# A change to a kernel

A Trainium2 kernel in Tile. Each change is traced through the code before it is run; then its result is given, and at the end why.

## The inputs

From the reference program:

~~~python
D_MODEL = 1024
BATCH = 1
SEQ = 2048
DEPTH = 1
GRID_W = 64
MEM_TOKENS = 256
MLSTM_HEADS = 4
MLSTM_QK_DIM = 64
MLSTM_V_DIM = 128
MLSTM_CHUNK = 64
MLSTM_CONV = 5
NA_HEADS = 8
NA_HEAD_DIM = 32
NA_WIN_ROWS = 8
NA_WIN_COLS = 16
MEM_HEADS = 4
MEM_HEAD_DIM = 64
N_BRANCH = 3
D_FF = 4 * D_MODEL
EPS = 1e-6
MLSTM_QK_W = MLSTM_HEADS * MLSTM_QK_DIM
MLSTM_V_W = MLSTM_HEADS * MLSTM_V_DIM
NA_W = NA_HEADS * NA_HEAD_DIM
MEM_W = MEM_HEADS * MEM_HEAD_DIM
IN_SPLITS = (2 * MLSTM_QK_W, MLSTM_V_W, MLSTM_V_W, 2 * MLSTM_HEADS, 2 * MLSTM_HEADS,
             3 * NA_W, MEM_W, N_BRANCH * D_MODEL)
D_IN = sum(IN_SPLITS)
kernel_name = 'hybrid_mlstm_natten_memxattn_block'
_drawn_inputs = setup_inputs
def setup_inputs(seed: int = 0) -> dict:
    key = jax.random.key(seed)
    ks = jax.random.split(key, 24)
    nrm = lambda k, shape, scale: jax.random.normal(k, shape, jnp.float32) * scale
    gain = lambda k, shape: 1.0 + 0.1 * jax.random.normal(k, shape, jnp.float32)
    L = DEPTH
    f_bias = (jnp.linspace(3.0, 6.0, MLSTM_HEADS, dtype=jnp.float32)[None, None, :]
              + nrm(ks[8], (L, 2, MLSTM_HEADS), 0.1))
    return {
        'x': nrm(ks[0], (BATCH, SEQ, D_MODEL), 1.0),
        'mem': nrm(ks[1], (BATCH, MEM_TOKENS, D_MODEL), 1.0),
        'g_mix': gain(ks[2], (L, D_MODEL)),
        'w_in': nrm(ks[3], (L, D_MODEL, D_IN), D_MODEL ** -0.5),
        'conv_w': nrm(ks[4], (L, MLSTM_CONV, 2 * MLSTM_QK_W), MLSTM_CONV ** -0.5),
        'conv_b': nrm(ks[5], (L, 2 * MLSTM_QK_W), 0.02),
        'b_igate': nrm(ks[6], (L, 2, MLSTM_HEADS), 0.1),
        'b_fgate': f_bias,
        'g_mlstm': gain(ks[7], (L, MLSTM_V_W)),
        'w_proj_mlstm': nrm(ks[9], (L, MLSTM_V_W, D_MODEL), MLSTM_V_W ** -0.5),
        'g_na_q': gain(ks[10], (L, NA_HEAD_DIM)),
        'g_na_k': gain(ks[11], (L, NA_HEAD_DIM)),
        'rpb': nrm(ks[12], (L, NA_HEADS, 2 * NA_WIN_ROWS - 1, 2 * NA_WIN_COLS - 1), 0.1),
        'w_proj_na': nrm(ks[13], (L, NA_W, D_MODEL), NA_W ** -0.5),
        'g_mem': gain(ks[14], (L, D_MODEL)),
        'w_mem_kv': nrm(ks[15], (L, D_MODEL, 2 * MEM_W), D_MODEL ** -0.5),
        'g_mem_q': gain(ks[16], (L, MEM_HEAD_DIM)),
        'g_mem_k': gain(ks[17], (L, MEM_HEAD_DIM)),
        'w_proj_mem': nrm(ks[18], (L, MEM_W, D_MODEL), MEM_W ** -0.5),
        'w_out': nrm(ks[19], (L, D_MODEL, D_MODEL), D_MODEL ** -0.5),
        'g_ffn': gain(ks[20], (L, D_MODEL)),
        'w_up': nrm(ks[21], (L, D_MODEL, D_FF), D_MODEL ** -0.5),
        'w_down': nrm(ks[22], (L, D_FF, D_MODEL), D_FF ** -0.5),
    }
def setup_inputs(seed=0):
    import zlib
    import numpy as np
    out = dict(_drawn_inputs(seed))
    spreads = {}
    factors = {'conv_b': 32.004,
     'b_igate': 64.0,
     'g_na_q': 6.629,
     'g_na_k': 6.582,
     'rpb': 28.737,
     'g_mem': 6.754,
     'g_mem_q': 8.0,
     'g_mem_k': 8.0,
     'g_mlstm': 7.255}
    for name, (base, spread) in spreads.items():
        noise = np.random.default_rng([zlib.crc32(name.encode()), seed]).standard_normal(out[name].shape)
        drawn = base * np.exp(spread * noise) if base else spread * noise
        out[name] = __import__('jax').numpy.asarray(drawn.astype(out[name].dtype))
    for name, factor in factors.items():
        out[name] = (out[name] * factor).astype(out[name].dtype)
    return out
~~~

## The kernel

This version passes the check below. Parts that the changes do not touch are left out, as marked.

~~~python
import numpy as np
import concourse.bass as bass
from concourse import mybir
F32 = mybir.dt.float32
F32R = mybir.dt.float32r
BF16 = mybir.dt.bfloat16
AF = mybir.ActivationFunctionType
ALU = mybir.AluOpType
AX = mybir.AxisListType
PSUM = bass.MemoryType.PSUM
DRAM = bass.MemoryType.DRAM
D = 1024
S = 2048
TB = 512
NB = S // TB
EPS = 1e-6
# ... lines 17 to 28 stand in the diff
    def ps(self, tag, shape=(128, 512)):
        self.n += 1
# ... lines 31 to 45 stand in the diff
        self.n += 1
        raw = self.p_w.tile([128, 2, 512], F32, name=f"wr_{self.n}", tag="wraw", bufs=2)
        nc.sync.dma_start(raw, src.rearrange("(k p) n -> p k n", p=128))
        w = self.p_w.tile([128, 2, 2, 512], F32R, name=f"ws_{self.n}", tag="wsp", bufs=6)
# ... lines 50 to 57 stand in the diff
        mm(out, lhs[0], rhs[1], start=False, stop=False)
        mm(out, lhs[1], rhs[0], start=False, stop=last)
    def run(self):
        tc = self.tc
        with tc.tile_pool(name="c", bufs=1) as self.p_c, \
             tc.tile_pool(name="dr", bufs=1, space=DRAM) as self.p_d, \
             tc.tile_pool(name="ps", bufs=1, space=PSUM) as self.p_ps_, \
             tc.tile_pool(name="w", bufs=1) as self.p_w, \
             tc.tile_pool(name="s2", bufs=14) as self.p_s2:
# ... lines 67 to 69 left out
            with tc.tile_pool(name="h", bufs=1) as self.p_h:
# ... lines 71 to 73 left out
                with tc.tile_pool(name="ml", bufs=1) as self.p_ml:
# ... lines 75 to 81 left out
    def debug(self):
        for k, ap in self.a.items():
            if k.startswith("dbg_"):
                src = self.scr[k[4:]]
                if isinstance(src, list):
# ... lines 87 to 90 left out
    def consts(self):
        nc, a = self.nc, self.a
        ct = lambda name, shape, dt=F32: self.p_c.tile(shape, dt, name=name)
        self.ident = ct("ident", [128, 128])
# ... lines 95 to 101 stand in the diff
    def scratch(self):
        d = lambda name, shape, dt=F32: self.p_d.tile(shape, dt, name=name)
        self.scr = dict(
            qk=d("s_qk", [128, 4, S]),
            v=[d(f"s_v{b}", [TB, 512]) for b in range(NB)],
            og=[d(f"s_o{b}", [TB, 512]) for b in range(NB)],
            gate=[d(f"s_g{b}", [24, 128, TB]) for b in range(NB)],
            qs=d("s_qs", [96, 8, 2, 8, 128]),
            ks=d("s_ks", [96, 8, S]),
            vna=d("s_vna", [S, 256]),
            hf=[d(f"s_hf{c}", [128, 512]) for c in range(S // 128)],
            hna=d("s_hna", [128, 2, 2, S]),
            hmem=d("s_hmem", [128, 2, 2, S]),
            x2=[d(f"s_x2{b}", [TB, D]) for b in range(NB)],
            ig=d("s_ig", [8, S]),
# ... lines 117 to 135 stand in the diff
        for t, src in enumerate(srcs):
            xt = src()
            ss = self.small(1)
# ... lines 139 to 142 left out
            nc.vector.scalar_tensor_tensor(xh, xt, r, gbc, ALU.mult, ALU.mult)
            for g in range(2):
                p = self.ps("tr", (128, 4, 128))
# ... lines 146 to 150 left out
                nc.scalar.activation(hi, p, AF.Copy)
                nc.vector.tensor_tensor(lo, p, hi.bitcast(F32), ALU.subtract)
# ... lines 153 to 159 left out
    def phase_1(self):
# ... lines 161 to 180 left out
        nc.vector.tensor_scalar(self.gna[:, 0:1], gna[:, 0:1], 32 ** -0.5, None, ALU.mult)
        nc.vector.tensor_copy(self.gna[:, 1:2], gna[:, 1:2])
        self.mem_setup()
        for b in range(NB):
            self.block_a(b)
        self.drain()
    def wsrc(self, w, c0, rows=range(4)):
        return [w[q * 256:(q + 1) * 256, c0:c0 + 512] for q in rows]
    def lhs_tok(self, hT, k, t):
        sl = slice(t * 128, (t + 1) * 128)
        return hT[:, 0, k, sl], hT[:, 1, k, sl]
    def tok_group(self, lhsT, w, t):
        p = self.ps("mm")
        for k in range(8):
            wq, kk = w[k // 2], k % 2
            self.mm3(p, self.lhs_tok(lhsT, k, t), (wq[:, 0, kk], wq[:, 1, kk]), k == 0, k == 7)
        return p
    def ch_group(self, w, c, rhs, ks=range(8)):
        p = self.ps("mm")
        cs = slice(c * 128, (c + 1) * 128)
        for k in ks:
            wq, kk = w[k // 2], k % 2
            self.mm3(p, (wq[:, 0, kk, cs], wq[:, 1, kk, cs]), (rhs[:, 0, k], rhs[:, 1, k]), k == ks[0], k == ks[-1])
        return p
    def block_a(self, b):
# ... lines 206 to 220 stand in the diff
        s = self.s2([128, 512])
# ... lines 222 to 280 stand in the diff
        last = b == NB - 1
        n = TB + 2 if last else TB
        self.n += 1
        z = self.p_a.tile([128, TB + 6], F32, name=f"cz_{self.n}", tag="cz", bufs=2)
        nc.vector.tensor_copy(z[:, 0:4], self.halo[:, c])
        nc.scalar.activation(z[:, 4:4 + TB], p, AF.Copy)
# ... lines 287 to 291 left out
        nc.vector.tensor_scalar(y, z[:, 0:n], self.cw[:, c, 0:1], self.cw[:, c, 5:6], ALU.mult, ALU.add)
        for k in range(1, 5):
            nc.vector.scalar_tensor_tensor(y, z[:, k:k + n], self.cw[:, c, k:k + 1], y, ALU.mult, ALU.add)
        th = self.p_a.tile([128, TB + 2], F32, name=f"ct_{self.n}", tag="cy", bufs=3)[:, :n]
        nc.scalar.activation(th, y, AF.Tanh, scale=8.0 if c < 2 else 1.0)
        nc.vector.scalar_tensor_tensor(y, th, 1.0, y, ALU.add, ALU.mult)
        j0 = 2 if b == 0 else 0
        t0 = b * TB - 2
        nc.sync.dma_start(self.scr["qk"][:, c, t0 + j0:t0 + n], y[:, j0:n])
    def ml_consts(self):
        nc, p = self.nc, self.p_ml
        t = lambda name, shape, dt=F32: p.tile(shape, dt, name=name)
        self.mask = []
        for d in range(2):
# ... lines 306 to 310 left out
            self.mask.append(m)
# ... lines 312 to 319 left out
                                pattern=[[-1, 4], [0, 128]], channel_multiplier=1)
        self.ep = t("ep", [4, 2, 2, 64])
        nc.vector.memset(self.ep, 0.0)
        nc.gpsimd.affine_select(out=self.ep, in_=self.ep, compare_op=ALU.not_equal, fill=1.0, base=0,
                                pattern=[[-2, 2], [-1, 2], [0, 64]], channel_multiplier=1)
        self.rd = []
        for i in range(3):
            r = t(f"rd{i}", [36, 4, 128])
            nc.vector.memset(r, 0.0)
            nc.vector.tensor_copy(r[32:36], self.bd)
            self.rd.append(r)
        self.nrd = 0
        self.at = []
        for i in range(2):
            r = t(f"at{i}", [36, TB])
            nc.vector.memset(r, 0.0)
            nc.vector.memset(r[0:4], 1.0)
            self.at.append(r)
        self.nat = 0
        self.carry = [None, None]
        self.rows = {}
        self.state = [None, None]
        self.gml = t("gml", [128, 512])
        raw = self.s2([128, 512])
        nc.sync.dma_start(raw, self.a["g_mlstm"])
        nc.vector.tensor_scalar(self.gml, raw, 0.5, None, ALU.mult)
    def row(self, tag, shape=(36, TB), bufs=2):
        self.n += 1
        return self.p_ml.tile(list(shape), F32, name=f"{tag}_{self.n}", tag=tag, bufs=bufs)
    def ml_logsig(self):
        nc = self.nc
        view = lambda ap: ap.rearrange("r (s t) -> (r s) t", t=128)
        f, e, u, l = [self.s2([128, 128]) for _ in range(4)]
        nc.sync.dma_start(f, view(self.scr["fg"]))
        nc.scalar.activation(e, f, AF.Abs)
        nc.scalar.activation(e, e, AF.Exp, scale=-1.0)
        nc.vector.tensor_scalar(u, e, 1.0, None, ALU.add)
        nc.scalar.activation(l, u, AF.Ln)
        nc.vector.scalar_tensor_tensor(u, u, -1.0, e, ALU.add, ALU.subtract)
        nc.scalar.activation(e, l, AF.Exp, scale=-1.0)
        nc.vector.tensor_tensor(u, u, e, ALU.mult)
        nc.vector.tensor_tensor(l, l, u, ALU.subtract)
        nc.vector.scalar_tensor_tensor(l, f, 0.0, l, ALU.min, ALU.subtract)
        nc.sync.dma_start(view(self.scr["lf"]), l)
    def ml_block(self, d, b):
        nc = self.nc
        ig = self.row("r_i", (4, TB))
        lf = self.row("r_f", (4, TB))
        nc.sync.dma_start(ig, self.scr["ig"][4 * d:4 * d + 4, b * TB:(b + 1) * TB])
        nc.sync.dma_start(lf, self.scr["lf"][4 * d:4 * d + 4, b * TB:(b + 1) * TB])
# ... lines 370 to 383 stand in the diff
        bs = self.row("r_b", (4, TB), bufs=1)
        nc.vector.tensor_tensor_scan(rev(bs), self.reset, rev(lf), 0.0, ALU.mult, ALU.add)
        m = self.row("r_m", (4, TB + 1), bufs=2)
        cm, ce = (m[:, 1:], m[:, 0:1]) if d == 0 else (m[:, :TB], m[:, TB:])
        if self.carry[d] is None:
            nc.vector.memset(ce, NEG)
        else:
            nc.vector.tensor_copy(ce, self.carry[d])
        nc.vector.tensor_tensor_scan(rev(cm), rev(lf), rev(ig), ce, ALU.add, ALU.max)
        self.carry[d] = m[:, TB:] if d == 0 else m[:, 0:1]
        at = self.at[self.nat % 2]
        self.nat += 1
        nc.vector.tensor_tensor(at[32:36], ig, bs, ALU.subtract)
        r = self.row("r_r", (4, TB))
        nc.vector.tensor_tensor(r, bs, cm, ALU.subtract)
        w = self.row("r_w", (4, TB), bufs=1)
        ms = (m[:, 0:TB] if d == 0 else m[:, 1:]).rearrange("p (c t) -> p c t", t=128)
        ms = ms[:, :, 0:1] if d == 0 else ms[:, :, 127:128]
# ... lines 402 to 408 stand in the diff
            nc.scalar.activation(wb[:, j], p, AF.Copy)
        p = self.ps("mx", (128, 4, 128))
        for c in range(4):
            nc.tensor.transpose(p[:, c, 0:4], cm[:, c * 128:(c + 1) * 128], self.ident[0:4, 0:4])
# ... lines 413 to 419 stand in the diff
        first = c == (0 if d == 0 else 15)
        final = c == (15 if d == 0 else 0)
        tl = 127 if d == 0 else 0
        R = self.rows[d, b]
        qk = self.s2([128, 4, 128])
        nc.sync.dma_start(qk, self.scr["qk"][:, :, c * 128:(c + 1) * 128])
        v1 = self.p_ml.tile([128, 4, 129], F32, name=f"v1_{d}_{c}", tag="v1", bufs=2)
        nc.gpsimd.memset(v1[:, :, 128:129], 1.0)
        nc.sync.dma_start(v1[:, :, 0:128], self.scr["v"][b][cs].rearrange("t (h e) -> t h e", h=4))
        rd = self.rd[self.nrd % 3]
        self.nrd += 1
        nc.gpsimd.tensor_tensor(rd[0:4], self.bd, R["r"][:, cs].unsqueeze(1).to_broadcast([4, 4, 128]), ALU.mult)
        yield
        pd = self.ps("mx", (128, 4, 128))
        nc.tensor.matmul(pd, R["at"][:, cs], rd, start=True, stop=False)
        nc.tensor.matmul(pd, self.identb, self.mask[d], start=False, stop=True)
        de = self.s2([128, 4, 128])
        nc.scalar.activation(de, pd, AF.Exp)
        pt = self.s2([128, 4, 128])
        par = lambda x, i: x.rearrange("p (a b) t -> p a b t", b=2)[:, :, i]
        for i in range(2):
            psc = self.ps("mx", (128, 2, 128))
            hp = slice(i * 64, i * 64 + 64)
            for j in range(2):
                nc.tensor.matmul(psc[:, j], qk[hp, 2 + j], qk[hp, j], start=True, stop=True)
            nc.vector.tensor_tensor(par(pt, i), psc, par(de, i), ALU.mult)
        yield
        if not final:
            pk = self.ps("mx", (128, 4, 64))
            for j in range(2):
                nc.tensor.transpose(pk.rearrange("p a b -> p (a b)")[:, j * 128:(j + 1) * 128], qk[:, 2 + j], self.ident)
            kw = self.row("kw", (128, 4, 64))
            nc.vector.tensor_tensor(kw, pk, de[:, :, tl:tl + 1].to_broadcast([128, 4, 64]), ALU.mult)
        if not first:
            qw = self.row("qw", (128, 2, 128))
            nc.gpsimd.tensor_tensor(qw, qk[:, 0:2], R["wb"][:, :, cs], ALU.mult)
        yield
        C = self.state[d]
        pn = [self.ps("mx", (128, 2, 129)) for _ in range(2)]
        for h in range(4):
            hp = slice((h % 2) * 64, (h % 2) * 64 + 64)
            o = pn[h % 2][:, h // 2]
            nc.tensor.matmul(o, pt[:, h], v1[:, h], start=True, stop=first)
            if not first:
                nc.tensor.matmul(o, qw[hp, h // 2], C[hp, h // 2], start=False, stop=True)
        if not final:
            pu = self.ps("mx", (128, 2, 129))
            for h in range(4):
                hp = slice((h % 2) * 64, (h % 2) * 64 + 64)
                nc.tensor.matmul(pu[hp, h // 2], kw[:, h], v1[:, h], start=True, stop=True)
            Cn = self.row("C%d" % d, (128, 2, 129))
            for j in range(2):
                if first:
                    nc.vector.tensor_copy(Cn[:, j], pu[:, j])
                else:
                    nc.vector.scalar_tensor_tensor(Cn[:, j], C[:, j], R["wb"][:, j, cc * 128 + tl:cc * 128 + tl + 1],
                                                   pu[:, j], ALU.mult, ALU.add)
            self.state[d] = Cn
        den = self.small(4)
        for j in range(2):
            nc.scalar.activation(den[:, j::2], pn[j][:, :, 128], AF.Abs)
        nc.vector.tensor_tensor(den, den, R["em"][:, cc], ALU.max)
        rec = self.small(4)
        nc.vector.reciprocal(rec, den)
        h = self.s2([128, 4, 128])
# ... lines 485 to 491 stand in the diff
        yield
        hf = self.s2([128, 4, 128])
        nc.sync.dma_start(hf, self.scr["hf"][c].rearrange("t (h e) -> t h e", h=4))
        og = self.s2([128, 512])
        nc.sync.dma_start(og, self.scr["og"][b][cs])
        nc.vector.tensor_tensor(h, h, hf, ALU.add)
        nc.gpsimd.tensor_tensor(hf, h, h, ALU.mult)
        ss = self.small(4)
        nc.vector.tensor_reduce(ss, hf, AX.X, ALU.add)
        rs = self.rstd(ss, 128)
        nc.vector.scalar_tensor_tensor(og, og, 1.0, self.gml, ALU.add, ALU.mult)
        nc.vector.tensor_tensor(h, h, rs.unsqueeze(2).to_broadcast([128, 4, 128]), ALU.mult)
        h2 = h.rearrange("p a b -> p (a b)")
        nc.vector.tensor_tensor(h2, h2, og, ALU.mult)
        yield
# ... lines 507 to 514 stand in the diff
        z = self.s2([128, 16, 32])
        nc.scalar.activation(z.rearrange("p a b -> p (a b)"), p, AF.Copy)
        sq = self.s2([128, 16, 32])
        nc.gpsimd.tensor_tensor(sq, z, z, ALU.mult)
        ss = self.small(16)
        nc.vector.tensor_reduce(ss, sq, AX.X, ALU.add)
        r = self.rstd(ss, 32)
        yield
        t0 = b * TB + t * 128
        for qk in range(2):
            for hg in range(2):
                i0 = qk * 8 + hg * 4
                zn = self.p_a.tile([128, 4, 3, 32], F32, name=f"zn{self.n}_{i0}_{t}_{b}", tag="zn", bufs=2)
                for h in range(4):
                    i = i0 + h
                    nc.vector.tensor_scalar(zn[:, h], z[:, i].unsqueeze(1).to_broadcast([128, 3, 32]), r[:, i:i + 1], None, ALU.mult)
                pt = self.ps("tr", (128, 4, 128))
                for h in range(4):
                    nc.tensor.transpose(pt[0:96, h], zn[:, h].rearrange("p a b -> p (a b)"), self.ident)
                st = self.s2([128, 512], F32R)
                g = self.gna[:, qk:qk + 1]
                lo = slice(64, 96) if qk == 0 else slice(32, 64)
                if qk == 0:
                    for half in range(2):
                        sv = st[:, half * 256:(half + 1) * 256].rearrange("p (a c) -> p a c", c=32)
                        pv = pt.rearrange("p h (r c) -> p (h r) c", c=64)[:, :, half * 32:half * 32 + 32]
                        nc.scalar.activation(sv[0:96], pv[0:96], AF.Copy, scale=g)
                        nc.vector.scalar_tensor_tensor(sv[lo], pv[lo], g[lo], sv[lo].bitcast(F32), ALU.mult, ALU.subtract)
                        dst = self.scr["qs"][:, 2 * b + t // 2, half, hg * 4:hg * 4 + 4, (t % 2) * 64:(t % 2) * 64 + 64]
                        nc.sync.dma_start(dst, sv[0:96].rearrange("p (h r) c -> p h (r c)", r=2).bitcast(F32))
                else:
                    sv = st.rearrange("p (h t) -> p h t", h=4)
                    nc.scalar.activation(sv[0:96], pt[0:96], AF.Copy, scale=g)
                    nc.vector.scalar_tensor_tensor(sv[lo], pt[lo], g[lo], sv[lo].bitcast(F32), ALU.mult, ALU.subtract)
                    nc.sync.dma_start(self.scr["ks"][:, hg * 4:hg * 4 + 4, t0:t0 + 128], sv[0:96].bitcast(F32))
            yield
    def na_group(self, g):
# ... lines 552 to 557 left out
        for hg in range(2):
# ... lines 559 to 564 left out
            for half in range(2):
# ... lines 566 to 578 left out
                for h in range(4):
                    psc = self.ps("mx")
# ... lines 581 to 583 left out
                    mx = self.small(1)
                    nc.vector.tensor_tensor_reduce(sb[:, :nk], psc[:, :nk], bias[:, h, :nk], -1.0, 3e38, ALU.add, ALU.min, mx)
                    sm = self.small(1)
                    nc.scalar.activation(sb[:, :nk], sb[:, :nk], AF.Exp, scale=-1.0, bias=mx, accum_out=sm)
                    rs = self.small(1)
# ... lines 589 to 602 left out
                    pts.append(pt)
                    yield
                po = self.ps("mx")[:, 0:128]
                for j, (r0, n) in enumerate(kts):
# ... lines 607 to 609 left out
                hv = ho.rearrange("p l (r c) -> p l r c", c=64)[:, :, :, half * 32:half * 32 + 32]
                pv = po.rearrange("p (r c) -> p r c", c=32)
                nc.scalar.activation(hv[:, 0], pv, AF.Copy)
                nc.vector.tensor_tensor(hv[:, 1], pv, hv[:, 0].bitcast(F32), ALU.subtract)
                yield
            nc.sync.dma_start(self.scr["hna"][:, :, hg, g * 256:(g + 1) * 256], ho.bitcast(F32))
    def mem_setup(self):
# ... lines 617 to 620 left out
        nc.vector.tensor_scalar(self.gmqk[:, 0:1], gq[:, 0:1], 0.125, None, ALU.mult)
        nc.vector.tensor_copy(self.gmqk[:, 1:2], gq[:, 1:2])
        self.mk1 = p_a.tile([128, 4, 256], F32R, name="mk1")
        self.mklo = p_a.tile([64, 4, 256], F32R, name="mklo")
        self.mv = p_a.tile([128, 2, 256], F32, name="mv")
# ... lines 626 to 632 stand in the diff
            nc.scalar.activation(z, p, AF.Copy)
            nc.vector.tensor_copy(self.mv[:, t], z[:, 256:512])
            pt = self.mem_norm(z[:, 0:256])
            hi = self.mk1[:, :, t * 128:(t + 1) * 128]
            nc.scalar.activation(hi, pt, AF.Copy, scale=self.gmqk[:, 1:2])
            nc.vector.scalar_tensor_tensor(self.mklo[:, :, t * 128:(t + 1) * 128], pt[0:64], self.gmqk[0:64, 1:2],
                                           hi[0:64].bitcast(F32), ALU.mult, ALU.subtract)
    def mem_norm(self, z):
        nc = self.nc
        z4 = z.rearrange("p (h e) -> p h e", h=4)
        sq = self.s2([128, 4, 64])
        nc.gpsimd.tensor_tensor(sq, z4, z4, ALU.mult)
        ss = self.small(4)
        nc.vector.tensor_reduce(ss, sq, AX.X, ALU.add)
        r = self.rstd(ss, 64)
        zn = self.s2([128, 4, 2, 64])
        for h in range(4):
            nc.vector.tensor_scalar(zn[:, h], z4[:, h].unsqueeze(1).to_broadcast([128, 2, 64]), r[:, h:h + 1], None, ALU.mult)
        pt = self.ps("tr", (128, 4, 128))
# ... lines 652 to 654 left out
    def mem_unit(self, b, t, z):
        nc = self.nc
        pt = self.mem_norm(z[:, 256:512])
        q = self.s2([128, 4, 128], F32R)
        g = self.gmqk[:, 0:1]
        nc.scalar.activation(q, pt, AF.Copy, scale=g)
        nc.vector.scalar_tensor_tensor(q[64:128], pt[64:128], g[64:128], q[64:128].bitcast(F32), ALU.mult, ALU.subtract)
        yield
        ptp = []
        for hp in range(2):
            psc = self.ps("mx", (128, 2, 256))
            for j in range(2):
                h = 2 * hp + j
                nc.tensor.matmul(psc[:, j], q[:, h], self.mk1[:, h], start=True, stop=False)
                nc.tensor.matmul(psc[:, j], q[0:64, h], self.mklo[:, h], start=False, stop=True)
            nm = self.small(2)
            nc.vector.tensor_reduce(nm, psc, AX.X, ALU.max, negate=True)
            sm = self.small(2)
            e = self.s2([128, 2, 256])
            for j in range(2):
                nc.scalar.activation(e[:, j], psc[:, j], AF.Exp, bias=nm[:, j:j + 1], accum_out=sm[:, j:j + 1])
            rs = self.small(2)
            nc.vector.reciprocal(rs, sm)
            for j in range(2):
                nc.vector.tensor_scalar(e[:, j], e[:, j], rs[:, j:j + 1], None, ALU.mult)
            tp = self.ps("tr", (128, 4, 128))
            for j in range(2):
                for kt in range(2):
                    nc.tensor.transpose(tp[:, 2 * j + kt], e[:, j, kt * 128:(kt + 1) * 128], self.ident)
            pT = self.s2([128, 4, 128])
            nc.scalar.activation(pT, tp, AF.Copy)
            ptp.append(pT)
            yield
        po = self.ps("mx", (128, 4, 128))
        for hp in range(2):
            for kt in range(2):
                for j in range(2):
                    h = 2 * hp + j
                    nc.tensor.matmul(po[j * 64:(j + 1) * 64, hp], self.mv[:, kt, h * 64:(h + 1) * 64], ptp[hp][:, 2 * j + kt],
                                     start=kt == 0, stop=kt == 1, tile_position=(0, j * 64))
        ho = self.s2([128, 2, 2, 128], F32R)
        nc.scalar.activation(ho[:, 0], po[:, 0:2], AF.Copy)
        nc.vector.tensor_tensor(ho[:, 1], po[:, 0:2], ho[:, 0].bitcast(F32), ALU.subtract)
        t0 = b * TB + t * 128
        nc.sync.dma_start(self.scr["hmem"][:, :, :, t0:t0 + 128], ho.bitcast(F32))
        yield
    def phase_3(self):
        for b in reversed(range(NB)):
            self.block_b1(b)
    def block_b1(self, b):
        nc, a = self.nc, self.a
        mix = self.p_b.tile([128, 2, 8, TB], F32R, name=f"mix{b}", tag="mix", bufs=2)
        ts = slice(b * TB, (b + 1) * TB)
        nc.sync.dma_start(mix[:, :, 0:4].bitcast(F32), self.scr["hm"][b])
        for l in range(2):
            nc.sync.dma_start(mix[:, l, 4:6].bitcast(F32), self.scr["hna"][:, l, :, ts])
            nc.sync.dma_start(mix[:, l, 6:8].bitcast(F32), self.scr["hmem"][:, l, :, ts])
# ... lines 712 to 720 stand in the diff
                for br in range(3):
                    g = self.s2([128, 512])
                    nc.sync.dma_start(g, self.scr["gate"][b][br * 8 + n])
                    p = self.ch_group(w, cc, mix, kr[br])
                    nc.vector.scalar_tensor_tensor(g, g, 1.0, p, ALU.add, ALU.mult)
                    if acc is None:
                        acc = g
                    else:
                        nc.vector.tensor_tensor(acc, acc, g, ALU.add)
                    self.pump(1)
# ... lines 731 to 737 stand in the diff
                nc.sync.dma_start(xr, a["x"][r0:r0 + 128, half * 512:half * 512 + 512])
                p = self.tok_group(yT, w, t)
                nc.vector.tensor_tensor(xr, xr, p, ALU.add)
                nc.sync.dma_start(self.scr["x2"][b][t * 128:(t + 1) * 128, half * 512:half * 512 + 512], xr)
                self.pump(1)
    def phase_4(self):
        nc, a = self.nc, self.a
        nc.sync.dma_start(self.gbc, a["g_ffn"])
        for b in reversed(range(NB)):
            acc = []
            def loader(t, b=b, acc=acc):
                def load():
                    x = self.p_m.tile([128, D], F32, name=f"acc{b}_{t}", tag="acc", bufs=8)
                    nc.sync.dma_start(x, self.scr["x2"][b][t * 128:(t + 1) * 128])
                    acc.append(x)
                    return x
                return load
            xT = self.p_m.tile([128, 2, 8, TB], F32R, name=f"x2T{b}", tag="x2T", bufs=1)
            self.norm_transpose([loader(t) for t in range(4)], xT)
# ... lines 757 to 764 stand in the diff
                        nc.scalar.activation(r, p, AF.Relu)
                        s = self.s2([128, 512])
                        nc.vector.scalar_tensor_tensor(s, p, 0.0, r, ALU.max, ALU.mult)
                        t_ = self.p_m.tile([128, 2, TB], F32R, name=f"aT{b}_{c}_{half}_{cc}", tag="aT", bufs=11)
                        nc.scalar.activation(t_[:, 0], s, AF.Copy)
# ... lines 770 to 777 stand in the diff
                        for k in range(8):
                            wq, kk = w[k // 2], k % 2
                            self.mm3(p, (aT[k][:, 0, ts], aT[k][:, 1, ts]), (wq[:, 0, kk], wq[:, 1, kk]), k == 0, k == 7)
                        x = acc[t][:, half * 512:half * 512 + 512]
                        nc.vector.tensor_tensor(x, x, p, ALU.add)
                        if c == 3:
                            r0 = b * TB + t * 128
                            nc.sync.dma_start(a["out"][r0:r0 + 128, half * 512:half * 512 + 512], x)
class PsPool:
    BUFS = dict(mm=2, tr=2, mx=4)
    def __init__(self, pool):
        self.pool = pool
    def tile(self, shape, dt, name, tag, padded_shape=None):
        n = int(np.prod(shape[1:]))
        t = self.pool.tile([128, 512], dt, name=name, tag=tag, bufs=self.BUFS[tag])
        t = t[:, :n]
        if len(shape) == 3:
            t = t.rearrange("p (a b) -> p a b", b=shape[2])
        return t
def _rpb_layout(rpb):
    h = rpb.shape[0]
# ... lines 799 to 801 left out
    for half in range(2):
        for c in range(32):
            qc = half * 32 + c
            cs = min(max(qc - 8, 0), 48)
# ... lines 806 to 811 left out
def layout(inp):
# ... lines 813 to 823 left out
    return dict(
        x=g["x"], mem=g["mem"], g_mix=bc(g["g_mix"]), g_ffn=bc(g["g_ffn"]), g_mem=bc(g["g_mem"]),
        w_in=w, w_if=wif.reshape(8, 128, 100).transpose(1, 0, 2), b_if=bif,
# ... lines 827 to 830 left out
        w_proj_na=g["w_proj_na"], w_proj_mem=g["w_proj_mem"], w_out=g["w_out"],
        w_up=g["w_up"], w_down=g["w_down"])
# ... lines 833 to 847 left out
~~~

## The check

Each version is built for the chip and then run in the instruction-level simulator with its race detector on. The run must end, and the outputs must be finite and agree with the reference within bounds. A version can fail by a data race, a semaphore race, a deadlock, NaN or inf, wrong values, a read of memory that it has not written, or a refusal by the build. The simulator fills memory that was never written with NaN and refuses most reads of bytes that still belong to an earlier tile. Tile gives a tile its slot at its first write; tiles of one tag take their slots in the order in which the code first writes them, while other ready work may be reordered; a deadlock over slots is found when the kernel is built.

## Change 1, to the kernel above

~~~diff
--- before.py
+++ after.py
@@ -17,12 +17,18 @@
 NEG = -1e30
 FF = 4096
 ROWS, GW = 32, 64
+GATES_1 = {0: [], 1: [], 2: [2], 3: [3]}
+GATES_2 = [1, 0]
+SPILL = [0, 1]
+RATE = {0: 3, 1: 3, 2: 3, 3: 4}
+RATE_2 = 3
 PIECES = dict(qk=0, v=512, o=1024, naqk=1552, navm=2064, gate=2576)
 class Body:
     def __init__(self, tc, a):
         self.tc, self.nc, self.a = tc, tc.nc, a
         self.n = 0
-        self.todo = []
+        self.todo, self.soon = [], []
+        self.wplan, self.wnext = self.plan(), None
     def s2(self, shape, dt=F32, bufs=None):
         self.n += 1
         return self.p_s2.tile(shape, dt, name=f"s2_{self.n}", tag="s2", padded_shape=None)
@@ -31,15 +37,15 @@
         return self.p_ps.tile(list(shape), F32, name=f"{tag}_{self.n}", tag=tag, padded_shape=[128, 512] if len(shape) == 2 else None)
     def pump(self, k):
         for _ in range(k):
-            while self.todo:
-                g = self.todo[0]
+            while self.soon or self.todo:
+                q = self.soon or self.todo
                 try:
-                    next(g)
+                    next(q[0])
                     break
                 except StopIteration:
-                    self.todo.pop(0)
+                    q.pop(0)
     def drain(self):
-        while self.todo:
+        while self.soon or self.todo:
             self.pump(1)
     def wquarter(self, src):
         nc = self.nc
@@ -50,8 +56,33 @@
         nc.scalar.activation(w[:, 0], raw, AF.Copy)
         nc.vector.tensor_tensor(w[:, 1], raw, w[:, 0].bitcast(F32), ALU.subtract)
         return w
-    def wpiece(self, srcs):
-        return [self.wquarter(s) for s in srcs]
+    def plan(self):
+        a = self.a
+        win = a["w_in"]
+        out = [self.wsrc(a["w_mem_kv"], 0)]
+        gates = [self.wsrc(win, PIECES["gate"] + 512 * j) for j in range(6)]
+        for b in range(NB):
+            out += [self.wsrc(win, PIECES[n]) for n in ("naqk", "navm", "qk", "v", "o")]
+            for g in GATES_1[b]:
+                out += gates
+        for g in GATES_2:
+            out += gates
+        for b in range(NB):
+            for half in range(2):
+                cols = slice(half * 512, half * 512 + 512)
+                out.append([a["w_proj_mlstm"][0:256, cols], a["w_proj_mlstm"][256:512, cols],
+                            a["w_proj_na"][:, cols], a["w_proj_mem"][:, cols]])
+            out += [self.wsrc(a["w_out"], 512 * j) for j in range(2)]
+        for b in range(NB):
+            for c in range(4):
+                out += [self.wsrc(a["w_up"], c * 1024 + 512 * j) for j in range(2)]
+                out += [[a["w_down"][c * 1024 + q * 256:c * 1024 + (q + 1) * 256, j * 512:j * 512 + 512] for q in range(4)]
+                        for j in range(2)]
+        return out
+    def take(self):
+        w = self.wnext or [self.wquarter(s) for s in self.wplan.pop(0)]
+        self.wnext = [self.wquarter(s) for s in self.wplan.pop(0)] if self.wplan else None
+        return w
     def mm3(self, out, lhs, rhs, first, last):
         mm = self.nc.tensor.matmul
         mm(out, lhs[0], rhs[0], start=first, stop=False)
@@ -95,7 +126,7 @@
         nc.vector.memset(self.ident, 0.0)
         nc.gpsimd.affine_select(out=self.ident, in_=self.ident, compare_op=ALU.not_equal, fill=1.0,
                                 base=0, pattern=[[-1, 128]], channel_multiplier=1)
-        self.mhalf = ct("mhalf", [128, 64])
+        self.mhalf = ct("mhalf", [128, 16])
         nc.vector.memset(self.mhalf, -0.5)
         self.gbc = ct("gbc", [128, D])
         nc.sync.dma_start(self.gbc, a["g_mix"])
@@ -117,19 +148,19 @@
             fg=d("s_fg", [8, S]),
             lf=d("s_lf", [8, S]),
             hm=[d(f"s_hm{b}", [128, 2, 4, TB]) for b in range(NB)],
-            hT=[d(f"s_hT{b}", [128, 2, 8, TB]) for b in range(NB - 1)],
+            hT={b: d(f"s_hT{b}", [128, 2, 8, TB]) for b in SPILL},
         )
     def rstd(self, ss, n, out=None):
         nc = self.nc
         k = ss.shape[1]
         self.n += 1
-        r = self.p_c.tile([128, 64], F32, name=f"rs_{self.n}", tag="rs", bufs=4)[:, :k] if out is None else out
+        r = self.p_c.tile([128, 16], F32, name=f"rs_{self.n}", tag="rs", bufs=12)[:, :k] if out is None else out
         nc.gpsimd.tensor_scalar(r, ss, 1.0 / n, EPS, ALU.mult, ALU.add)
         nc.gpsimd.tensor_tensor(r, r, self.mhalf[:, :k], ALU.pow)
         return r
     def small(self, k):
         self.n += 1
-        return self.p_c.tile([128, 64], F32, name=f"sm_{self.n}", tag="sm", bufs=8)[:, :k]
+        return self.p_c.tile([128, 16], F32, name=f"sm_{self.n}", tag="sm", bufs=32)[:, :k]
     def norm_transpose(self, srcs, dst, gbc=None):
         nc = self.nc
         gbc = self.gbc if gbc is None else gbc
@@ -206,15 +237,29 @@
         nc, a = self.nc, self.a
         hT = self.p_h.tile([128, 2, 8, TB], F32R, name=f"hT{b}", tag="hT", bufs=1)
         self.norm_transpose([self.x_loader(a["x"][b * TB + t * 128:b * TB + (t + 1) * 128]) for t in range(4)], hT)
-        self.hT = hT
-        if b < NB - 1:
+        if b in SPILL:
             nc.sync.dma_start(self.scr["hT"][b], hT.bitcast(F32))
-        win = a["w_in"]
-        w = self.wpiece(self.wsrc(win, PIECES["qk"]))
+        w = self.take()
+        for t in range(4):
+            p = self.tok_group(hT, w, t)
+            self.soon.append(self.na_qk(b, t, p))
+            self.pump(RATE[b])
+        w = self.take()
+        for t in range(4):
+            p = self.tok_group(hT, w, t)
+            s = self.s2([128, 512])
+            nc.scalar.activation(s, p, AF.Copy)
+            r0 = b * TB + t * 128
+            nc.sync.dma_start(self.scr["vna"][r0:r0 + 128], s[:, 0:256])
+            self.soon.append(self.mem_unit(b, t, s))
+            self.pump(RATE[b])
+        w = self.take()
         for c in range(4):
             p = self.ch_group(w, c, hT)
             self.conv(b, c, p)
-            self.pump(1)
+            self.pump(RATE[b])
+        for g in {0: [0], 1: [1, 2], 2: [3, 4], 3: [5, 6, 7]}[b]:
+            self.todo.append(self.na_group(g))
         p = self.ps("mm", (128, 512))
         for k in range(8):
             self.mm3(p[0:100], (self.wif[:, 0, k], self.wif[:, 1, k]), (hT[:, 0, k], hT[:, 1, k]), k == 0, k == 7)
@@ -222,59 +267,52 @@
         nc.scalar.activation(s[0:100], p[0:100], AF.Identity, bias=self.bif)
         for j, name in enumerate(("ig", "ig", "fg", "fg")):
             nc.sync.dma_start(self.scr[name][4 * (j % 2):4 * (j % 2) + 4, b * TB:(b + 1) * TB], s[32 * j:32 * j + 4])
-        w = self.wpiece(self.wsrc(win, PIECES["naqk"]))
-        for t in range(4):
-            p = self.tok_group(hT, w, t)
-            self.todo.insert(0, self.na_qk(b, t, p))
-            self.pump(2)
-        w = self.wpiece(self.wsrc(win, PIECES["navm"]))
-        for t in range(4):
-            p = self.tok_group(hT, w, t)
-            s = self.s2([128, 512])
-            nc.scalar.activation(s, p, AF.Copy)
-            r0 = b * TB + t * 128
-            nc.sync.dma_start(self.scr["vna"][r0:r0 + 128], s[:, 0:256])
-            for _ in self.mem_unit(b, t, s):
-                pass
-            self.pump(2)
-        for g in {0: [0], 1: [1, 2], 2: [3, 4], 3: [5, 6, 7]}[b]:
-            self.todo.append(self.na_group(g))
-        w = self.wpiece(self.wsrc(win, PIECES["v"]))
+        w = self.take()
         for t in range(4):
             p = self.tok_group(hT, w, t)
             s = self.s2([128, 512])
             nc.scalar.activation(s, p, AF.Copy)
             nc.sync.dma_start(self.scr["v"][b][t * 128:(t + 1) * 128], s)
-            self.pump(6)
-        w = self.wpiece(self.wsrc(win, PIECES["o"]))
+            self.pump(RATE[b])
+        w = self.take()
         for t in range(4):
             p = self.tok_group(hT, w, t)
             s = self.s2([128, 512])
             nc.scalar.activation(s, p, AF.Tanh, scale=0.5)
             nc.sync.dma_start(self.scr["og"][b][t * 128:(t + 1) * 128], s)
-            self.pump(6)
+            self.pump(RATE[b])
+        if GATES_1[b]:
+            self.gates(b, hT, RATE[b])
+    def gates(self, b, hT, rate):
+        for j in range(6):
+            w = self.take()
+            for c in range(4):
+                p = self.ch_group(w, c, hT)
+                s = self.s2([128, 512])
+                self.nc.scalar.activation(s, p, AF.Tanh, scale=0.5)
+                self.nc.sync.dma_start(self.scr["gate"][b][4 * j + c], s)
+                self.pump(rate)
     def phase_2(self):
         nc, a = self.nc, self.a
         self.ml_consts()
         self.ml_logsig()
-        for b in range(NB):
-            self.todo.append(self.ml_block(0, b))
-        for b in reversed(range(NB)):
-            self.todo.append(self.ml_block(1, b))
-        for b in reversed(range(NB)):
-            if b < NB - 1:
-                hT = self.p_h.tile([128, 2, 8, TB], F32R, name=f"hT{b}g", tag="hT", bufs=1)
-                nc.sync.dma_start(hT.bitcast(F32), self.scr["hT"][b])
-            else:
-                hT = self.hT
-            for j in range(6):
-                w = self.wpiece(self.wsrc(a["w_in"], PIECES["gate"] + 512 * j))
-                for c in range(4):
-                    p = self.ch_group(w, c, hT)
-                    s = self.s2([128, 512])
-                    nc.scalar.activation(s, p, AF.Tanh, scale=0.5)
-                    nc.sync.dma_start(self.scr["gate"][b][4 * j + c], s)
-                    self.pump(2)
+        fwd = (x for b in range(NB) for x in self.ml_block(0, b))
+        bwd = (x for b in reversed(range(NB)) for x in self.ml_block(1, b))
+        def both():
+            live = [fwd, bwd]
+            while live:
+                for g in list(live):
+                    try:
+                        next(g)
+                    except StopIteration:
+                        live.remove(g)
+                yield
+        self.hdone = set()
+        self.todo.append(both())
+        for b in GATES_2:
+            hT = self.p_h.tile([128, 2, 8, TB], F32R, name=f"hT{b}g", tag="hT", bufs=1)
+            nc.sync.dma_start(hT.bitcast(F32), self.scr["hT"][b])
+            self.gates(b, hT, RATE_2)
         self.drain()
     def conv(self, b, c, p):
         nc = self.nc
@@ -370,14 +408,8 @@
         self.ml_rows(d, b, ig, lf)
         yield
         cs = range(4 * b, 4 * b + 4)
-        if d == 0:
-            for c in cs:
-                yield from self.ml_chunk(0, c)
-        else:
-            mix = self.p_ml.tile([128, 2, 4, TB], F32R, name=f"hm{b}", tag="hm", bufs=1)
-            for c in reversed(cs):
-                yield from self.ml_chunk(1, c, mix)
-            nc.sync.dma_start(self.scr["hm"][b], mix.bitcast(F32))
+        for c in (cs if d == 0 else reversed(cs)):
+            yield from self.ml_chunk(d, c)
     def ml_rows(self, d, b, ig, lf):
         nc = self.nc
         rev = (lambda x: x[:, ::-1]) if d else (lambda x: x)
@@ -402,7 +434,7 @@
         nc.vector.tensor_tensor(w.rearrange("p (c t) -> p c t", t=128), r.rearrange("p (c t) -> p c t", t=128),
                                 ms.to_broadcast([4, 4, 128]), ALU.add)
         nc.scalar.activation(w, w, AF.Exp)
-        wb = self.row("r_wb", (128, 2, TB), bufs=2)
+        wb = self.row("r_wb", (128, 2, TB), bufs=3)
         for j in range(2):
             p = self.ps("mx")
             nc.tensor.matmul(p, self.ep[:, j].rearrange("p a b -> p (a b)"), w, start=True, stop=True)
@@ -413,7 +445,7 @@
         em = self.row("r_em", (128, 4, 4))
         nc.scalar.activation(em, p[:, :, 0:4], AF.Exp, scale=-1.0)
         self.rows[d, b] = dict(at=at, r=r, wb=wb, em=em)
-    def ml_chunk(self, d, c, mix=None):
+    def ml_chunk(self, d, c):
         nc = self.nc
         b, cc = c // 4, c % 4
         cs = slice(cc * 128, cc * 128 + 128)
@@ -485,7 +517,8 @@
         for j in range(2):
             nc.vector.tensor_tensor(par(h, j), pn[j][:, :, 0:128],
                                     rec[:, j::2].unsqueeze(2).to_broadcast([128, 2, 128]), ALU.mult)
-        if d == 0:
+        if c not in self.hdone:
+            self.hdone.add(c)
             nc.sync.dma_start(self.scr["hf"][c], h.rearrange("p a b -> p (a b)"))
             yield
             return
@@ -507,8 +540,12 @@
         p = self.ps("tr", (128, 4, 128))
         for j in range(4):
             nc.tensor.transpose(p[:, j], h[:, j], self.ident)
-        nc.scalar.activation(mix[:, 0, 0:4, cs], p, AF.Copy)
-        nc.vector.tensor_tensor(mix[:, 1, 0:4, cs], p, mix[:, 0, 0:4, cs].bitcast(F32), ALU.subtract)
+        self.n += 1
+        hm = self.p_ml.tile([128, 2, 4, 128], F32R, name=f"hm_{self.n}", tag="hm", bufs=2)
+        nc.scalar.activation(hm[:, 0], p, AF.Copy)
+        nc.vector.tensor_tensor(hm[:, 1], p, hm[:, 0].bitcast(F32), ALU.subtract)
+        for l in range(2):
+            nc.sync.dma_start(self.scr["hm"][b][:, l, :, cs], hm[:, l].bitcast(F32))
         yield
     def na_qk(self, b, t, p):
         nc = self.nc
@@ -626,7 +663,7 @@
         mT = self.p_h.tile([128, 2, 8, TB], F32R, name="memT", tag="hT", bufs=1)
         gbc = self.x_loader(a["g_mem"])()
         self.norm_transpose([self.x_loader(a["mem"][t * 128:(t + 1) * 128]) for t in range(2)], mT, gbc)
-        w = self.wpiece(self.wsrc(a["w_mem_kv"], 0))
+        w = self.take()
         for t in range(2):
             p = self.tok_group(mT, w, t)
             z = self.s2([128, 512])
@@ -712,9 +749,7 @@
         yT = self.p_b.tile([128, 2, 8, TB], F32R, name=f"yT{b}", tag="yT", bufs=1)
         kr = [range(0, 4), range(4, 6), range(6, 8)]
         for half in range(2):
-            cols = slice(half * 512, half * 512 + 512)
-            w = self.wpiece([a["w_proj_mlstm"][0:256, cols], a["w_proj_mlstm"][256:512, cols],
-                             a["w_proj_na"][:, cols], a["w_proj_mem"][:, cols]])
+            w = self.take()
             for cc in range(4):
                 n = half * 4 + cc
                 acc = None
@@ -731,7 +766,7 @@
                 nc.scalar.activation(yT[:, 0, n], acc, AF.Copy, scale=0.5)
                 nc.vector.scalar_tensor_tensor(yT[:, 1, n], acc, 0.5, yT[:, 0, n].bitcast(F32), ALU.mult, ALU.subtract)
         for half in range(2):
-            w = self.wpiece(self.wsrc(a["w_out"], half * 512))
+            w = self.take()
             for t in range(4):
                 xr = self.s2([128, 512])
                 r0 = b * TB + t * 128
@@ -757,8 +792,7 @@
             for c in range(4):
                 aT = []
                 for half in range(2):
-                    f0 = c * 1024 + half * 512
-                    w = self.wpiece(self.wsrc(a["w_up"], f0))
+                    w = self.take()
                     for cc in range(4):
                         p = self.ch_group(w, cc, xT)
                         r = self.s2([128, 512])
@@ -770,8 +804,7 @@
                         nc.vector.tensor_tensor(t_[:, 1], s, t_[:, 0].bitcast(F32), ALU.subtract)
                         aT.append(t_)
                 for half in range(2):
-                    w = self.wpiece([a["w_down"][c * 1024 + q * 256:c * 1024 + (q + 1) * 256, half * 512:half * 512 + 512]
-                                     for q in range(4)])
+                    w = self.take()
                     for t in range(4):
                         p = self.ps("mm")
                         ts = slice(t * 128, (t + 1) * 128)
~~~

### Trace

1. The diff, hunk by hunk.
   - Constants: `GATES_1`, `GATES_2`, `SPILL`, `RATE`, `RATE_2`; `todo` gains a sibling `soon`; `wplan`/`wnext` are added.
   - `pump`/`drain`: `soon` is served before `todo`.
   - `wpiece` becomes `plan` and `take`, which writes the next piece's four quarters (tags `wraw` 2, `wsp` 6) before the current one is used.
   - `mhalf`, `rs`, `sm`: width 64 becomes 16; bufs 4 to 12 and 8 to 32. `scr["hT"]` becomes a dict for blocks 0 and 1.
   - `block_a`: order naqk, navm, qk, gates row, v, o, branch gates; `mem_unit` is now pumped.
   - `phase_2`: the forward and backward scans run alternately through `both()`; gates only for blocks 1 and 0.
   - `ml_block`/`ml_chunk`: `hm` becomes a 128-token tile, bufs 2; `r_wb` goes from 2 to 3; `hdone` decides who stores `hf`.
   - `mem_setup`, `block_b1`, `phase_4`: `take()` replaces `wpiece`.

2. Does `plan` hand out pieces in the order of use? First comes `w_mem_kv`, taken in `mem_setup` before any block. Each block takes naqk, navm, qk, v, o; blocks 2 and 3 then take six gate pieces, and `GATES_2` adds twelve. Phase 3 takes two projection pieces and two `w_out` pieces per block; phase 4 takes up, up, down, down per `c`. Reversed block order in those phases is harmless, because no source there names `b`. The gate columns run from 2576 to 2576+3072 = 5648 = `D_IN`. The orders match.

3. `take` has eight `wsp` tiles wanted against six slots. Is that a cycle? Tiles 0–3 are current, 4 and 5 take the free slots, and 6 and 7 wait for 0 and 1. Those are released by the four groups of the current piece, such as `self.tok_group(hT, w, t)`, which never read tiles 6 or 7. Other ready work may pass the blocked splits, and `wraw` serves only these splits, so the wait ends.

4. Do narrower tiles overflow? The largest `small(k)` and `rstd` width is 16 (`ss = self.small(16)` in `na_qk`). `sm` stays 32·64 = 2048 bytes, and `rs` falls from 1024 to 768. `r_wb` grows by 4096 bytes per partition, while `hm` falls from 16384 to 2·4096. Space shrinks on balance.

5. PSUM tag `mm` has two buffers, and `na_qk` keeps `p` until it starts. With t = 0, `pump(3)` runs to the third yield. At t = 1 the first `next` ends unit 0 at no cost and unit 1 starts in the same pump. Each `p` is therefore evacuated by `nc.scalar.activation(z.rearrange("p a b -> p (a b)"), p, AF.Copy)` before the next is made.
   `mem_unit` has four yields. Unit 0 does three at t = 0, unit 1 starts at t = 1, unit 2 at t = 2, and unit 3 starts in the qk stage. At worst about one further `s` waits in `s2` (14 slots). `na_group`'s own `s2` use stands partly in left-out lines, so that total cannot be formed.

6. Does `na_group` read `qs`, `ks` or `vna` before they are written? It is appended to `todo` after the block's naqk and navm loops, and `q = self.soon or self.todo` exhausts `soon` first. All `na_qk` writes therefore precede it in code.

7. Spilled activations: blocks 0 and 1 are stored by `if b in SPILL`, and `for b in GATES_2` loads just those two. Blocks 2 and 3 form their gates while `hT` is live. All four `scr["gate"]` lists get their 24 entries before phase 3.

8. `hdone` over the two scans: both have one yield after `ml_rows`, then four per chunk on a first visit and six on a second. They stay in step: forward chunk 7 and backward chunk 8 are first visits, then forward 8 and backward 7 are second visits. The `hf` store precedes its load in code in both directions.

9. Which tiles now outlive one direction's turn? `self.at` has two fixed tiles; forward takes 0, backward 1, alternating, so forward block 1 returns to `at[0]` after its own block 0 is finished. `r_r`, `r_wb` and `r_em` are last read in their own block's chunks, so at most one per direction is live. `v1`, `kw` and `qw` likewise; the C tags are per direction.
   In PSUM `mx`, a step's peak is `pn` twice and `pu`, three of four, all read before the step's yield.

10. `r_m` is different. `m = self.row("r_m", (4, TB + 1), bufs=2)` is unchanged, and `self.carry[d] = m[:, TB:] if d == 0 else m[:, 0:1]` is a view of that tile, not a copy. The view is read in the next block of the same direction by `nc.vector.tensor_copy(ce, self.carry[d])`. How many `m` tiles are live once both directions run?
    - First `next(fwd)`: `ml_rows(0, 0)`, carry None, memset of `ce`: M0 takes slot 0; `carry[0]` is in M0.
    - First `next(bwd)`: `ml_rows(1, 3)`, memset: M1 takes slot 1; `carry[1]` is in M1.
    - After four first-visit chunks each, `next(fwd)` enters `ml_rows(0, 1)`: M2 is wanted. Its first write is `tensor_copy(ce, self.carry[0])`, with `ce` in M2 and the source in M0.

11. Can either slot be released for M2? M0 has that copy itself as a pending reader, so M0 cannot be released before the copy runs, and the copy cannot run before M2 has a slot. M1 is still to be read by `tensor_copy(ce, self.carry[1])` in `ml_rows(1, 2)`. That copy is the first write of M3, which comes after M2 in the order of the tag. It too waits for M2.
    Reordering other work opens nothing: both slots end only through copies whose destinations need a slot of the same tag.

12. Did the old order avoid this? There, forward finished all four blocks first: M0 and M1 alternated with one old tile and one new, two in all. When backward began, the last forward tile had no further reader, and the backward `carry[1]` was None, so its first write was a memset. Two slots sufficed only because one direction at a time held a carry. Interleaving makes it two carries plus a new tile, three against two. The diff raises `r_wb` to three and leaves `r_m` at two.

13. Remaining hunks: the `hm` tile is written by ScalarE and VectorE and stored by two DMAs `for l in range(2)`, each from [128, 4, 128] to the matching slice; `cs` is the 128-column slice. Phase 3 reads `scr["hm"][b]` after `self.drain()` at the end of phase 2. These shapes agree.

14. Weighing: the prefetch, queue and spill changes close on the printed lines, with `s2` totals partly unseen. The `r_m` cycle depends on no timing, since three live tiles compete for two slots at forward block 1. A slot deadlock is found while the kernel is being built, before any value is computed. The forecast is a deadlock on tag `r_m` at the second forward block.

Verdict before the run: it deadlocks (chance of passing: 4 in 100).

### Result

The version deadlocked.

~~~text
DeadlockException: Deadlock detected!
Tile hT0g_13920 (needed by I-13921, InstDMACopy from kernel.py::314) is waiting for a slot of tag 'hT' of pool 'h' (bufs=1); all of that tag's slots are held by hT1g_11090.
Tile r_m_2173_11792 (needed by I-11793, InstTensorCopy from kernel.py::423) is waiting for a slot of tag 'r_m' of pool 'ml' (bufs=2); all of that tag's slots are held by r_m_2011_11146, r_m_2022_11175.
Tile r_i_2336_12472 (needed by I-12474, InstDMACopy from kernel.py::406) is waiting for a slot of tag 'r_i' of pool 'ml' (bufs=2); all of that tag's slots are held by r_i_2170_11786, r_i_2181_11815.
Tile r_f_2337_12473 (needed by I-12475, InstDMACopy from kernel.py::407) is waiting for a slot of tag 'r_f' of pool 'ml' (bufs=2); all of that tag's slots are held by r_f_2171_11787, r_f_2182_11816.
Tile r_b_2183_11819 (needed by I-11820, InstTensorScalarPtr from kernel.py::417) is waiting for a slot of tag 'r_b' of pool 'ml' (bufs=1); all of that tag's slots are held by r_b_2172_11790.
Tile v1_0_5_12012 (needed by I-12013, InstMemset from kernel.py::459) is waiting for a slot of tag 'v1' of pool 'ml' (bufs=2); all of that tag's slots are held by v1_0_4_11874, v1_1_11_11880.
Tile mm_2268_12180 (needed by I-12181, InstMatmult from kernel.py::88) is waiting for a slot of tag 'mm' of pool 'ps' (bufs=2); all of that tag's slots are held by mm_2212_11926, mm_2244_12070.
Tile wr_2360_12542 (needed by I-12543, InstDMACopy from kernel.py::54) is waiting for a slot of tag 'wraw' of pool 'w' (bufs=2); all of that tag's slots are held by wr_2242_12060, wr_2243_12065.
Tile ws_2242_12062 (needed by I-12063, InstActivation from kernel.py::56) is waiting for a slot of tag 'wsp' of pool 'w' (bufs=6); all of that tag's slots are held by ws_2116_11546, ws_2117_11551, ws_2118_11556, ws_2119_11561, ws_2240_12052, ws_2241_12057.
If the tiles on a line above must be live at the same time, raise bufs= for their tag or give some of them another tag.
[cut]
~~~

## Trying a fix

Steps 10 to 12 hold: r_m_2173_11792 is forward block 1's tile, and its InstTensorCopy is the copy into ce. The holders r_m_2011_11146 and r_m_2022_11175 carry forward block 0 and backward block 3. Three slots are needed. The message is cut.

~~~diff
--- before.py
+++ after.py
@@ -416,5 +416,5 @@
         bs = self.row("r_b", (4, TB), bufs=1)
         nc.vector.tensor_tensor_scan(rev(bs), self.reset, rev(lf), 0.0, ALU.mult, ALU.add)
-        m = self.row("r_m", (4, TB + 1), bufs=2)
+        m = self.row("r_m", (4, TB + 1), bufs=3)
         cm, ce = (m[:, 1:], m[:, 0:1]) if d == 0 else (m[:, :TB], m[:, TB:])
         if self.carry[d] is None:
~~~

With three slots, the new tile is written while both carries live. Its copy then frees the older carry of its own direction for the next tile, so the count stays at three. One more row adds 513 * 4 = 2052 bytes before padding, against 8192 given back by hm and 4096 taken by r_wb. The main risk is a second slot cycle in s2, whose users stand partly in left-out lines, or one in the cut part of the message. Chance of passing: 86 in 100.

The patched version passed the check.

The run confirms that the third `r_m` slot ends the cycle and that no second deadlock stands behind it; the patched version was not run on a chip. The patch cures the fault for the check and keeps the two scans alternating. It gives up one more row of 2052 bytes before padding. A fixed [4, 1] carry tile per direction, copied from `m`, would be another place to mend; no run tested that.

## Why change 1 failed

A tile stays live while a stored view of it has a reader to come. Slots of one tag go out in the order of first writes, so a first write that reads an older tile of its own tag needs both at once. The rule on `bufs=` is in the message: tiles that "must be live at the same time" need more slots or another tag.

In the kernel before the change the same lines were safe because all forward blocks preceded the backward ones, and in the first backward block the first write of `m` is `nc.vector.memset(ce, NEG)`, which reads no older tile.

On a chip. The build stops while the instructions are being ordered, so no program exists and nothing reaches a chip.

The trace in hindsight. Steps 10 to 12 decided it. The patched version, with nothing altered but the count of that tag, passed.

Step 3 is false in one count: slots are released by "the four groups of the current piece". `mem_setup` runs two groups on its piece, and `block_b1` runs twelve (four `cc`, three `br`) on each projection piece. The conclusion that the wait ends does not depend on it, and the passing run bears it out.

Step 5 counts with three pumps per group, which holds for blocks 0 to 2 only. `RATE` is 4 in block 3, where `mem_unit` 0 makes all four yields at t = 0 and unit 3 starts at t = 3 rather than in the qk stage; its conclusion on `p` stands.

Step 5 left the `s2` total open because `na_group` is partly left out. The failing run stopped before settling it; the patched version built and passed with the 14 slots unchanged.

To carry over. When two sequential generators are made to alternate, count for each shared tag the tiles kept alive across blocks through stored views such as `self.carry[d]`, plus the new tile whose first write reads one of them, and compare that with `bufs`.
